# A change to a kernel

A Trainium2 kernel in raw Bass. Each change is traced through the code before it is run; then its result is given, and at the end why.

## The inputs

From the reference program:

~~~python
D_MODEL = 1024
BATCH = 1
SEQ = 1024
DEPTH = 1
GRID_W = 64
CTX_LEN = 256
N_MIXERS = 3
MIX_SHORTCONV = 0
MIX_HYENA = 1
MIX_ATTN = 2
CONV_W = 3
EPS = 1e-6
HY_ORDER = 2
HY_EMB = 33
HY_BANDS = (HY_EMB - 1) // 2
HY_FILTER_HIDDEN = 64
HY_FAST_DECAY = 0.3
HY_SLOW_DECAY = 1.5
HY_TARGET = 1e-2
HEAD_DIM = 128
N_Q_HEADS = D_MODEL // HEAD_DIM
N_KV_HEADS = 2
Q_PER_KV = N_Q_HEADS // N_KV_HEADS
AXIS_DIM = HEAD_DIM // 2
ROPE_THETA = 10000.0
Q_BLOCK = 128
N_EXPERTS = 16
EC_CAPACITY_FACTOR = 2
D_EXPERT = D_MODEL
CHUNK = 64
D_MLSTM = D_MODEL // 2
D_POOL = D_MODEL - D_MLSTM
N_HEADS = 4
HEAD_DIM_2 = D_MLSTM // N_HEADS
CONV_WIDTH = 4
POOL_WINDOWS = (2, 4, 8, 16)
N_POOL_GROUPS = len(POOL_WINDOWS)
POOL_GROUP_DIM = D_POOL // N_POOL_GROUPS
N_EXPERT_GROUPS = 4
EXPERTS_PER_GROUP = 8
N_EXPERTS_2 = N_EXPERT_GROUPS * EXPERTS_PER_GROUP
TOP_K = 2
D_EXPERT_2 = D_MODEL // 2
MOE_BLOCK = 128
COL_U = 0
COL_V = COL_U + D_MLSTM
COL_O = COL_V + D_MLSTM
def setup_inputs(seed=0):
    out = dict(first_inputs(seed))
    for name, value in second_inputs(seed + 1).items():
        if name != "x":
            out[name + "_2"] = value
    return out
def setup_inputs(seed=0):
    import zlib
    import numpy as np
    out = dict(_drawn_inputs(seed))
    spreads = {}
    factors = {'conv_b_2': 2.721,
     'b_igate_2': 64.0,
     'mlstm_norm_g_2': 4.834,
     'b_pool_2': 2.708,
     'b_router_group_2': 12.265,
     'b_router_expert_2': 4.507,
     'final_g_2': 7.713}
    for name, (base, spread) in spreads.items():
        noise = np.random.default_rng([zlib.crc32(name.encode()), seed]).standard_normal(out[name].shape)
        drawn = base * np.exp(spread * noise) if base else spread * noise
        out[name] = jnp.asarray(drawn.astype(out[name].dtype))
    for name, factor in factors.items():
        out[name] = (out[name] * factor).astype(out[name].dtype)
    return out
~~~

## The kernel

This version passes the check below. Parts that the changes do not touch are left out, as marked.

~~~python
from contextlib import ExitStack
import concourse.bass as bass
from concourse import mybir
from concourse.alu_op_type import AluOpType as ALU
F32 = mybir.dt.float32
F32R = mybir.dt.float32r
U32 = mybir.dt.uint32
ACT = mybir.ActivationFunctionType
AX = mybir.AxisListType.X
P = 128
D = 1024
T = 1024
NT = T // P
KD = D // P
# ... lines 15 to 20 left out
CAP1 = 2 * T // E1
E2 = 32
F2 = 512
# ... lines 24 to 30 stand in the diff
    q_mm pm_ready pv hn_tr num_out final_in dve_steps cols_tr mod_mm xn_done
    tr_lo sums_out sums2_out sums_in row_cols row_tr row_copied rows_out rows_here c_here mid_tr tr_mid v_mm pool_steps neg_out mb_in mask_done exp_done small_ready small_exp sq_out intra_out kt_mm kw_out st_mm c_ready hd_out cell_w ov_l last_y last_out m2_row m2_dst rows_known aff_ready halves_out affT_tr m1_xT_lo m1_hid m1_hT_lo if_lo v_odd if_mm pool_mm k_mm k_out s_mm
    hn_ready q_out
"""
class Steps:
    def __init__(self, eng, sem):
        self.eng, self.sem, self.n, self.extra = eng, sem, 0, 0
    def mark(self, ins):
        ins.then_inc(self.sem, 1)
        self.n += 1
    def wait(self):
        self.eng.wait_ge(self.sem, self.extra + self.n)
# ... lines 43 to 63 left out
def build(nc, ctx, io, out, room):
    def sb(name, shape, dt=F32, scope=ctx):
        return scope.enter_context(nc.sbuf_tensor(name, shape, dt))
# ... lines 67 to 76 left out
    rows_dram = dram("rows_dram", [2, 4, D])
    ring = sb("ring", [P, RING, D])
    rows = sb("rows", [P, 2, P])
# ... lines 80 to 97 left out
    xz = sb("xz", [P, KD, T])
    ps = ctx.enter_context(nc.psum_tensor("ps", [P, 8, 512], F32))
    one = ExitStack()
    gate_ffn_row = sb("gate_ffn_row", [P, D], scope=one)
    acc = sb("acc", [P, D], scope=one)
    mixer = ExitStack()
    hH = sb("hH", [P, KD, T], F32R, mixer)
    hL = sb("hL", [P, KD, T], F32R, mixer)
    wH = sb("wH", [P, 3, D], F32R, mixer)
    wL = sb("wL", [P, 3, D], F32R, mixer)
    gate_c = sb("gate_c", [P, T], scope=mixer)
    cv = sb("cv", [P, T + 2], scope=mixer)
    vtmp = sb("vtmp", [P, 2, 512], scope=mixer)
    acc2 = sb("acc2", [P, D], scope=mixer)
    mixer.close()
# ... lines 113 to 120 stand in the diff
    gate_row = sb("gate_row", [P, D], scope=outp)
    gain_row = sb("gain_row", [P, D], scope=outp)
    shift_row = sb("shift_row", [P, D], scope=outp)
    outp.close()
    moe = ExitStack()
# ... lines 126 to 129 left out
    affT = sb("affT", [2 * E1, 2, T // 2], scope=moe)
# ... lines 131 to 167 left out
    final_row = sb("final_row", [P, D], scope=moe)
    otok = sb("otok", [P, 1], U32, moe)
    last_tok = sb("last_tok", [P, 1], U32, moe)
# ... lines 171 to 176 stand in the diff
    tB = sb("tB", [P, T], scope=two)
    num = sb("num", [P, NT, P + 1], scope=two)
# ... lines 179 to 185 left out
    proj = ExitStack()
    gH = sb("gH", [P, KD, T], F32R, proj)
    gL = sb("gL", [P, KD, T], F32R, proj)
    uH = sb("uH", [P, 2, D], F32R, proj)
    uL = sb("uL", [P, 2, D], F32R, proj)
    w_ifH = sb("w_ifH", [P, KD, 36], F32R, proj)
# ... lines 192 to 197 stand in the diff
    kw = ring[:, 7, :]
    pm = [ring[:, 8 + u, :] for u in range(2)]
# ... lines 200 to 209 left out
    S = {}
    for name in SEMS.split():
        S[name] = ctx.enter_context(nc.semaphore(name))
    lines = [
# ... lines 214 to 222 left out
        [("rows_here", 64), ("rows_here_2", 64)],
        [("var_ready", 2), ("var_ready_2", 2), ("hv_ready", 4)],
        [("rstd_ready", 2), ("rstd_ready_2", 2), ("hr_ready", 4)],
        [("split_done", 4 * KD), ("d2_split", 3 * KD)],
        [("split_hi", 4 * KD), ("d2_hi", 3 * KD)],
        [("f_part", 3 * KD), ("d2_part", 16)],
# ... lines 229 to 258 left out
    past = {}
# ... lines 260 to 284 left out
    def summed(b, part):
        return next(SUM_AT[f] + i + 1 for f in range(KD) for i, at in enumerate(SUMS[f]) if at == (b, part, 7))
# ... lines 287 to 299 left out
    def static(q):
        return isinstance(q, int)
# ... lines 302 to 314 left out
    w_in2, w_out2 = (io[n].rearrange("(k p) n -> p k n", p=P) for n in ("w_in_2", "w_out_2"))
    m2_g, m2_u = (io[n].rearrange("e (p k) n -> e p (k n)", p=P) for n in ("w_expert_gate_2", "w_expert_up_2"))
# ... lines 317 to 322 stand in the diff
    def d2_at(m):
        return (m % D2_RING, m // D2_RING) if m < 20 else (m - 16, 0)
    d2_uses = [sum(d2_at(m)[0] == s for m in range(24)) for s in range(RING)]
    used2 = [u + 2 * E1 + d2_uses[s] for s, u in enumerate(used1)]
# ... lines 327 to 364 left out
    def _(sp):
        def ada_chunk(src, q, a, k, j, first=False):
            if not first:
                sp.wait_ge(S["ada_done"], 4 * q + a - ADA_RING + 1)
                if not static(q):
                    settle(sp)
            sp.dma_start(ring[:, SPLIT_RING + a % ADA_RING, :],
                         src[:, k, bass.ds(D * j, D)]).then_inc(ring_in[SPLIT_RING + a % ADA_RING], 16)
        def split_chunk(src, q, m, n, first=False):
            if not first:
                sp.wait_ge(S["split_done"], 6 * q + m - SPLIT_RING + 1)
# ... lines 376 to 378 left out
            sp.dma_start(slot.rearrange("p (k n) -> p k n", n=n) if n < D else slot,
                         src).then_inc(ring_in[m % SPLIT_RING], 16)
        def in_chunks(q, r):
            for p, part in enumerate((1, 2, 0)):
                split_chunk(w_in1[:, :, bass.ds((2 * q + r) * P + part * D, P)], q, 3 * r + p, P,
                            first=static(q) and q == 0)
# ... lines 385 to 415 left out
        def m1_step(q, r):
            e = 2 * q + r
            for c in range(24):
# ... lines 419 to 428 left out
                if c < 16:
                    n, kp = c // 8, (c % 8) // 2
                    src = (moe_g, moe_u)[c % 2][e, :, 2 * kp:2 * kp + 2, 512 * n:512 * n + 512]
                    dst = ring[:, s, :].rearrange("p (k n) -> p k n", k=2)
                else:
                    src, dst = moe_d[e, :, c - 16, :], ring[:, s, :]
                sp.dma_start(dst, src).then_inc(ring_in[s], 16)
        in_pairs(sp, E1, m1_step)
        def d2_chunk(m, src, n):
# ... lines 438 to 445 left out
            sp.dma_start(slot.rearrange("p (k n) -> p k n", n=n) if n < D else slot, src).then_inc(ring_in[s], 16)
        for m in range(4):
            d2_chunk(m, w_in2[:, 2 * m:2 * m + 2, F2:2 * F2], F2)
        for m in range(4, 16):
            first = (0, FIRST_P, FIRST_O)[(m - 4) // 4] + (m % 4) * P
# ... lines 451 to 453 left out
        sp.wait_ge(S["hy_done"], 4)
        sp.wait_ge(S["pool_out"], 4)
        output_stage("_2", x1_tiles)
        def m2_chunk(q, r, c):
# ... lines 458 to 465 left out
            if c < 8:
                src = (m2_g, m2_u)[c % 2][s, :, D * (c // 2):D * (c // 2) + D]
            else:
                src = m2_d[s - 1, :, c - 8, :]
            sp.dma_start(ring[:, slot, :], src).then_inc(ring_in[slot], 16)
# ... lines 471 to 476 left out
        def overflow(b):
            e = sp.value_load(oexp_u[0:1, bass.ds(b, 1)], min_val=0, max_val=E2 - 1)
            for c in range(12):
                sp.wait_ge(S["m2_lo"], 12 * b + 12 * E2 - RING + c + 1 + past["m2_lo"])
                settle(sp)
                if c < 8:
                    src = (m2_g, m2_u)[c // 4][e, :, D * (c % 4):D * (c % 4) + D]
                else:
                    src = m2_d[e, :, c - 8, :]
                sp.dma_start(ring[:, c, :], src).then_inc(ring_in[c], 16)
# ... lines 487 to 490 left out
        for t in range(NT):
            sp.wait_ge(S["final_done"], t + 1)
# ... lines 493 to 496 left out
    def _(pool):
        pool.memset(ones[:], 1.0).then_inc(S["consts"], 1)
        pool.memset(ident[:], 0.0).then_inc(S["consts"], 1)
        pool.memset(neghalf[:], -0.5).then_inc(S["consts"], 1)
        pool.wait_ge(S["consts"], 3)
        pool.affine_select(out=ident[:], in_=ident[:], compare_op=ALU.not_equal, fill=1.0, base=0,
                           pattern=[[-1, P]], channel_multiplier=1).then_inc(S["consts"], 1)
# ... lines 504 to 516 left out
        b_groups, b_experts = (io[n].rearrange("a b -> (a b)").partition_broadcast(P)
                               for n in ("b_router_group_2", "b_router_expert_2"))
        for dst, src in ((w_if[:], w_in2[:, :, 3 * F2:3 * F2 + 8]),
# ... lines 520 to 523 left out
            pool.dma_start(dst, src).then_inc(S["small_in"], 16)
# ... lines 525 to 528 left out
        for part in range(6):
            pool.wait_ge(S["ada_done"], summed(B, part))
# ... lines 531 to 533 left out
                pool.dma_start(sums_dram[part], acc[:]).then_inc(S["sums_out"], 16)
        def store_rows(n, b):
            pool.wait_ge(S["row_copied" + b], 1 + past["row_copied" + b])
# ... lines 537 to 544 stand in the diff
                if static(q) and s == NT:
                    return
                pool.wait_ge(S["x1_done" + b], s + 1 + past["x1_done" + b])
# ... lines 548 to 553 stand in the diff
                if not static(q):
                    settle(pool)
# ... lines 556 to 561 stand in the diff
        store_rows(0, "")
        pool.wait_ge(S["z_done"], KD)
        load_rows(0, "")
        output_stage("", x1_tiles, h2_tiles)
        store_rows(1, "_2")
        def gather(q, r):
# ... lines 568 to 571 left out
            pool.indirect_dma_start(out=xs[r], out_offset=None, in_=h2_dram,
                                    in_offset=bass.IndirectOffsetOnAxis(ap=tok_in[r][:, 0:1], axis=0)
                                    ).then_inc(xs_in[r], 16)
        def add_rows(q, r):
# ... lines 576 to 580 left out
            pool.indirect_dma_start(out=x1_dram, in_=ys[r], in_offset=None, compute_op=ALU.add,
                                    out_offset=bass.IndirectOffsetOnAxis(ap=tok_out[r][:, 0:1], axis=0)
# ... lines 583 to 607 left out
        def head_mask(h):
# ... lines 609 to 616 left out
            pool.dma_start(mB, neg_dram[h].partition_broadcast(P)).then_inc(S["mb_in"], 16)
# ... lines 618 to 620 left out
        def pool_sums(g):
            own, dst = tA[:], xz[:, 4 + g, :]
            pool.wait_ge(S["d2_out"], 5 + g)
            src, span = own, 1
            while span < WINDOWS[g]:
# ... lines 626 to 628 left out
                src, span = to, 2 * span
            return src
        def pool_difference(g, src):
            own, dst = tA[:], xz[:, 4 + g, :]
# ... lines 633 to 635 left out
            pool.tensor_tensor(dst[:, 0:16], edge[:], own[:, 0:16], ALU.subtract).then_inc(S["branch"], 1)
# ... lines 637 to 639 left out
        pool.wait_ge(S["m1_lo"], 24 * E1)
        for dst, name in ((wq, "w_q_2"), (wk, "w_k_2"), (wp[:], "w_pool_2")):
            pool.dma_start(dst, io[name].rearrange("h d e -> d h e")).then_inc(S["cell_w"], 16)
# ... lines 643 to 657 left out
        output_stage("_2", x3_tiles, h4_tiles)
# ... lines 659 to 770 left out
    def _(act):
        act.wait_ge(S["rows_zero"], 1)
        def row_load(b, name):
            first, n = row_at[b][name]
            act.dma_start(rows[first:first + n, b, :], io[name]).then_inc(
# ... lines 776 to 781 left out
        act.wait_ge(S["consts"], 3)
# ... lines 783 to 800 left out
        def normed_row1(t):
            act.wait_ge(S["rstd_ready"], t // 4 + 1)
            act.activation(xz[:, t, :], xz[:, t, :], ACT.Copy, scale=stat[:, 2, t:t + 1]).then_inc(S["xn_done"], 1)
        def split_hi(q, m, dst, freed=None):
# ... lines 805 to 807 left out
            act.activation(dst, ring[:, m % SPLIT_RING, :], ACT.Copy).then_inc(S["split_hi"], 1)
# ... lines 809 to 841 left out
        def f_step(q, r):
            f = 2 * q + r
            act.wait_ge(S["f_part"], 3 * f + 1)
            if not (static(q) and f == 0):
                act.wait_ge(S["cv_done"], f)
            act.activation(gate_c[:].rearrange("p (a b) -> p a b", a=2), ps[:, 0:2, :],
                           ACT.Copy).then_inc(S["c_copied"], 1)
            if r == 0:
                in_splits(q, 1)
# ... lines 851 to 873 stand in the diff
                    token_slice(q, 1) if r == 0 else token_slice(q + 1, 0)
                if not (static(q) and s == 0):
                    act.wait_ge(S["tr2" + b], s + past["tr2" + b])
                    act.activation(h2T[:].rearrange("p (a b) c -> p a (b c)", a=2), ps[:, 4:6, :],
                                   ACT.Copy).then_inc(S["h2T_ready" + b], 1)
# ... lines 879 to 883 left out
        act.wait_ge(S["zs_lo"], NT)
# ... lines 885 to 889 left out
        def m1_split(e, m, waits):
# ... lines 891 to 893 left out
            act.activation(mH[:, m % WSETS, :], ring[:, m % RING, :], ACT.Copy).then_inc(S["m1_hi"], 1)
        def x_hi(e, r, j):
            act.wait_ge(S["m1_xT"], 2 * e + j + 1)
            act.activation(xsH[:, r, 4 * j:4 * j + 4, :].rearrange("p a b -> p (a b)"), ps[:, 6 + j, :],
                           ACT.Copy).then_inc(S["m1_xT_hi"], 1)
        row_copy("_2")
# ... lines 900 to 902 left out
        def m1_step(q, r):
            e = 2 * q + r
            for m in range(24):
# ... lines 906 to 909 left out
                if m == 19 or m == 23:
                    j = m // 23
                    act.wait_ge(S["m1_hT"], 2 * e + j + 1)
                    act.activation(hidH[:, 4 * j:4 * j + 4, :].rearrange("p a b -> p (a b)"), ps[:, 2 * j, :],
                                   ACT.Copy).then_inc(S["m1_hT_hi"], 1)
# ... lines 915 to 919 left out
        def d2_hi(m):
# ... lines 921 to 924 left out
            dst = uH[:, m % 2, :] if m < 16 else woH[:, m - 16, :]
            act.activation(dst, ring[:, s, :], ACT.Copy).then_inc(S["d2_hi"], 1)
# ... lines 927 to 931 left out
        for g in range(2):
            act.activation(w_ifH[:, :, 32 * g:32 * g + 4], w_if[:, :, 4 * g:4 * g + 4], ACT.Copy).then_inc(S["if_hi"], 1)
# ... lines 934 to 937 left out
        for t in range(NT):
# ... lines 939 to 941 left out
            act.activation(tB[:], xz[:, t, :], ACT.Square, accum_out=stat[:, 0, t:t + 1]).then_inc(S["sq_done_2"], 1)
# ... lines 943 to 954 left out
        for i, t in enumerate((4, 6, 0, 2)):
            act.wait_ge(S["v_mm"], 2 * i + 1)
            act.activation(vt[:, t, :, 0:P], ps[:, t, :].rearrange("p (h d) -> p h d", h=4),
                           ACT.Copy).then_inc(S["v_even"], 1)
# ... lines 959 to 978 left out
        def intra_sums(h):
            if h:
                act.wait_ge(S["hn_tr"], h)
            for group, chunks in enumerate(((0, 3), (3, 6), (6, 8))):
                act.wait_ge(S["pv"], 3 * h + group + 1)
                lo, hi = chunks
                act.activation(num[:, lo:hi, :], ps[:, 4 + 2 * (group % 2), 0:(P + 1) * (hi - lo)].rearrange(
                    "p (a b) -> p a b", a=hi - lo), ACT.Copy).then_inc(S["intra_out"], 1)
# ... lines 987 to 989 left out
        def head_queries(h):
            act.wait_ge(S["q_mm"], h + 1)
            act.activation(qT[h % 2].rearrange("p (a b) -> p a b", a=2), ps[:, 4:6, :], ACT.Copy,
                           scale=P ** -0.5).then_inc(S["q_out"], 1)
            act.wait_ge(S["k_mm"], h + 1)
            act.activation(kT.rearrange("p (a b) -> p a b", a=2), ps[:, 6:8, :], ACT.Copy).then_inc(S["k_out"], 1)
        def weighted_keys(h):
            act.wait_ge(S["kt_mm"], h + 1)
            act.wait_ge(S["small_exp"], h + 1)
            for j in range(NT):
                ins = act.activation(kw[:, P * j:P * j + P], ps[:, 4 + j // 4, (j % 4) * P:(j % 4 + 1) * P], ACT.Copy,
# ... lines 1001 to 1006 stand in the diff
                squares(3)
            act.wait_ge(S["d2_part"], m + 1 + past["d2_part"])
            if i < 8:
                if i:
                    act.wait_ge(S["branch"], i)
                act.activation(tA[:].rearrange("p (a b) -> p a b", a=2), pair, ACT.Copy).then_inc(S["d2_out"], 1)
            else:
                act.wait_ge(S["branch"], 8)
# ... lines 1015 to 1021 stand in the diff
                gates()
            if i == 2:
# ... lines 1024 to 1028 left out
                intra_sums(n - 5)
                squares(n - 5)
            if 0 <= n - 3 < 4:
# ... lines 1032 to 1039 stand in the diff
        act.wait_ge(S["route2_b"], 1 + past["route2_b"])
        act.activation(r2[:, 5, :], r2[:, 5, :], ACT.Exp).then_inc(S["route2_exp"], 1)
        act.dma_start(final_row[:], io["final_g_2"].rearrange("a b -> (a b)").partition_broadcast(P)
                      ).then_inc(S["final_in"], 16)
        def m2_hi(q, r, c):
# ... lines 1045 to 1048 left out
            act.activation(mH[:, wset, :], ring[:, slot, :], ACT.Copy).then_inc(S["m2_hi"], 1)
        def x_hi2(e, r, j):
            act.wait_ge(S["m2_xT"], 2 * e + j + 1 + past["m2_xT"])
            act.activation(xsH[:, r, 4 * j:4 * j + 4, :].rearrange("p a b -> p (a b)"), ps[:, 7 - j, :],
                           ACT.Copy).then_inc(S["m2_xT_hi"], 1)
        def y_copy(q, r):
# ... lines 1055 to 1057 left out
            act.activation(ys[r].rearrange("p (a b) -> p a b", a=2), ps[:, 4:6, :], ACT.Copy,
                           scale=slot_w[:, bass.ds(e, 1)]).then_inc(S["m2_y"], 1)
# ... lines 1060 to 1062 left out
        def m2_step(q, r):
            s = 2 * q + r
            for c in range(12):
# ... lines 1066 to 1073 left out
                if c == 8:
                    act.wait_ge(S["m2_hT"], s + past["m2_hT"])
                    act.activation(hidH[:, 0:4, :].rearrange("p a b -> p (a b)"), ps[:, 6, :],
                                   ACT.Copy).then_inc(S["m2_hT_hi"], 1)
# ... lines 1078 to 1085 left out
        def overflow(b):
            used, hi = past["m2_used"] + 12 * E2, past["m2_xT_hi"] + 2 * E2
            for c in range(12):
                if c == 6:
# ... lines 1090 to 1093 left out
                    act.activation(ys[0].rearrange("p (a b) -> p a b", a=2), ps[:, 4:6, :], ACT.Copy,
                                   scale=slot_w[:, bass.ds(b + (E2 - 1), 1)]).then_inc(S["ov_y"], 1)
# ... lines 1096 to 1100 left out
                act.activation(mH[:, c % WSETS, :], ring[:, c, :], ACT.Copy).then_inc(S["m2_hi"], 1)
            for j in range(2):
                act.wait_ge(S["ov_hT"], 2 * b + j + 1 + past["ov_hT"])
                act.activation(hidH[:, 2 * j:2 * j + 2, :].rearrange("p a b -> p (a b)"), ps[:, 6 + j, 0:256],
                               ACT.Copy).then_inc(S["ov_h"], 1)
            for j in range(2):
                act.wait_ge(S["m2_xT"], 2 * b + 2 * E2 + 2 + j + 1 + past["m2_xT"])
                act.activation(xsH[:, 0, 4 * j:4 * j + 4, :].rearrange("p a b -> p (a b)"), ps[:, 2 + j, :],
                               ACT.Copy).then_inc(S["m2_xT_hi"], 1)
# ... lines 1110 to 1113 left out
        for half in range(2):
            act.activation(ys[1][:, 512 * half:512 * half + 512], ps[:, 4 + half, :], ACT.Copy,
                           scale=slot_w[:, bass.ds(blocks + (E2 - 1), 1)]).then_inc(S["last_y"], 1)
# ... lines 1117 to 1121 left out
    def _(dve):
        steps = Steps(dve, S["dve_steps"])
        dve.memset(rows[:], 0.0).then_inc(S["rows_zero"], 1)
        steps.mark(dve.memset(cv[:], 0.0))
        def ada_sum(q, a, k, first, silu_col, acc=acc):
            ada_landed(dve, q, a)
            slot = ring[:, SPLIT_RING + a % ADA_RING, :]
            if first:
                ins = dve.tensor_scalar(acc[:], slot, silu_c[:, silu_col + k:silu_col + k + 1], None, ALU.mult)
            else:
                dve.wait_ge(S["ada_done"], 4 * q + a)
                ins = dve.scalar_tensor_tensor(out=acc[:], in0=slot, scalar=silu_c[:, silu_col + k:silu_col + k + 1],
                                               in1=acc[:], op0=ALU.mult, op1=ALU.add)
            ins.then_inc(S["ada_done"], 1)
        def split_lo(q, m, high, dst):
            dve.wait_ge(S["split_hi"], 6 * q + m + 1)
            dve.tensor_tensor(dst, ring[:, m % SPLIT_RING, :], high.bitcast(F32),
                              ALU.subtract).then_inc(S["split_done"], 1)
# ... lines 1140 to 1151 left out
        dve.wait_ge(S["ada_done"], 2 * KD - 1)
        last_chunk = ring[:, SPLIT_RING + (2 * KD - 1) % ADA_RING, :]
        for half in range(2):
            at = slice(512 * half, 512 * half + 512)
            dve.scalar_tensor_tensor(out=acc2[:, at], in0=last_chunk[:, at], scalar=silu_c[:, KD - 1:KD],
                                     in1=acc2[:, at], op0=ALU.mult, op1=ALU.add
                                     ).then_inc(S[("half_sum", "ada_done")[half]], 1)
# ... lines 1159 to 1169 left out
        def token_lo(g):
# ... lines 1171 to 1180 left out
            at_g = (slice(None), c, slice(half * 512, half * 512 + 512))
            dve.tensor_tensor(hL[at_g], vtmp[:, g % 2, :], hH[at_g].bitcast(F32), ALU.subtract).then_inc(S["tr_lo"], 1)
# ... lines 1183 to 1188 left out
        def sums(f, b):
            for i, (of, part, k) in enumerate(SUMS[f]):
# ... lines 1191 to 1201 left out
        def row_columns(b, name, norm, norm_at):
            steps.mark(dve.tensor_tensor(mod[:, b, 16:48], ps[:, 7, 256 + 48 * b + 16:256 + 48 * b + 48],
                                         col(name, 16, 32), ALU.add))
# ... lines 1205 to 1210 stand in the diff
                dve.wait_ge(S["mod_mm"], 6)
                dve.wait_ge(S["sums2_out"], 64)
                row_columns(0, "ada_b", "norm_g", 8)
            dve.wait_ge(S["f_part"], 3 * f + 2)
            dve.wait_ge(S["c_copied"], f + 1)
            steps.wait()
            dve.tensor_tensor(cv[:, 1:T + 1].rearrange("p (a b) -> p a b", a=2), ps[:, 2:4, :],
# ... lines 1218 to 1220 left out
            steps.mark(dve.tensor_scalar(z, cv[:, 0:T], col("sc_conv", f), None, ALU.mult))
            for tap in (1, 2):
                steps.wait()
                steps.mark(dve.scalar_tensor_tensor(out=z, in0=cv[:, tap:tap + T], scalar=col("sc_conv", f + 8 * tap),
                                                    in1=z, op0=ALU.mult, op1=ALU.add))
            if not last:
# ... lines 1227 to 1236 stand in the diff
        def output_stage(b):
# ... lines 1238 to 1251 stand in the diff
                    slice_lo(q, 1) if r == 0 else slice_lo(q + 1, 0)
                if static(q) and s == NT:
# ... lines 1254 to 1260 stand in the diff
                h2t2, gate2 = (a[:].rearrange("p (a b) -> p a b", a=2) for a in (h2t, gate_row))
                steps.mark(dve.tensor_tensor(h2t2, ps[:, 2 * r:2 * r + 2, :], gate2, ALU.mult))
# ... lines 1263 to 1269 left out
                steps.mark(dve.scalar_tensor_tensor(out=h2t[:], in0=xt[:, r, :], scalar=stat[:, 6, 0:1],
                                                    in1=gain_row[:], op0=ALU.mult, op1=ALU.mult))
                steps.wait()
                dve.tensor_tensor(h2t[:], h2t[:], shift_row[:], ALU.add).then_inc(S["h2_done" + b], 1)
            in_pairs(dve, NT + 1, o_step, steps, 4)
        output_stage("")
        def step(ins):
            steps.mark(ins)
            steps.wait()
        dve.wait_ge(S["rt_done"], NT)
# ... lines 1280 to 1284 left out
        dve.tensor_tensor(lg1[:], lg1[:], by_expert(smax[:, 0, :]), ALU.subtract).then_inc(S["route1"], 1)
# ... lines 1286 to 1288 left out
        for half in range(2):
            own = slice(4 * half, 4 * half + 4)
# ... lines 1291 to 1320 left out
        def m1_split(e, m):
            dve.wait_ge(S["m1_hi"], 24 * e + m + 1)
            dve.tensor_tensor(mL[:, m % WSETS, :], ring[:, m % RING, :], mH[:, m % WSETS, :].bitcast(F32),
                              ALU.subtract).then_inc(S["m1_lo"], 1)
        def x_lo(e, r, j):
            dve.wait_ge(S["m1_xT_hi"], 2 * e + j + 1)
            part = xsH[:, r, 4 * j:4 * j + 4, :].rearrange("p a b -> p (a b)")
            dve.tensor_tensor(xsL[:, r, 4 * j:4 * j + 4, :].rearrange("p a b -> p (a b)"), ps[:, 6 + j, :],
                              part.bitcast(F32), ALU.subtract).then_inc(S["m1_xT_lo"], 1)
        def tokens(e, r, src):
            dve.tensor_copy(tok_in[r][:], slot_tok[:, bass.ds(e, 1)]).then_inc(S["m1_tok"], 1)
# ... lines 1332 to 1369 left out
        def d2_lo(m):
            high, dst = (uH[:, m % 2, :], uL[:, m % 2, :]) if m < 16 else (woH[:, m - 16, :], woL[:, m - 16, :])
# ... lines 1372 to 1440 left out
        def conv_branch(i):
            dve.wait_ge(S["d2_out"], i + 1)
            step(dve.tensor_scalar(xz[:, i, :], tA[:], col("conv_w_2", 12 + i), None, ALU.mult))
            for back in (1, 2, 3):
                ins = dve.scalar_tensor_tensor(out=xz[:, i, back:T], in0=tA[:, 0:T - back],
# ... lines 1446 to 1465 left out
        def chunk_states(h):
            dve.wait_ge(S["small_exp"], h + 1)
            for j in range(NT - 1):
# ... lines 1469 to 1473 left out
                if j == 0:
                    ins = dve.tensor_copy(cst[:, 0, :], new)
                else:
                    ins = dve.scalar_tensor_tensor(out=cst[:, j, :], in0=cst[:, j - 1, :], scalar=sm[:, h % 2, 2, j:j + 1],
# ... lines 1478 to 1480 left out
                else:
                    ins.then_inc(S["c_ready"], 1)
        def chunk_sums(h):
            for group, chunks in enumerate(((1, 2), (3, 4, 5), (6, 7))):
                dve.wait_ge(S["intra_out"], 3 * h + group + 1)
                for j in chunks:
                    ins = dve.scalar_tensor_tensor(out=num[:, j, :], in0=ps[:, 5 + 2 * (group % 2), (P + 1) * (j % 3):(P + 1) * (j % 3 + 1)],
# ... lines 1488 to 1492 left out
                ins.then_inc(S["num_out"], 1)
# ... lines 1494 to 1514 left out
        def pool_back(g):
            bank = 4 + 2 * (g % 2)
            dve.wait_ge(S["pool_mm"], g + 1)
            dve.tensor_scalar(xz[:, 4 + g, :].rearrange("p (a b) -> p a b", a=2), ps[:, bank:bank + 2, :],
                              col("b_pool_2", g), col("pool_scale_2", g), ALU.add, ALU.mult).then_inc(S["pool_out"], 1)
        dve.wait_ge(S["masks"], 7)
        for i in range(12):
# ... lines 1522 to 1528 left out
            if i == 2:
                dve.wait_ge(S["gate_cols"], 1 + past["gate_cols"])
                for j in range(3):
                    src = ps[:, 6, 32 * j:32 * j + 32].rearrange("p (t h) -> p t h", h=4)
                    dve.tensor_copy(gcol[:, j, :, :], src).then_inc(S["gcol_ready"], 1)
# ... lines 1534 to 1553 left out
            if 0 <= n - 5 < 4:
                head_norm(n - 5)
            for g in ((0,), (1, 2), (3,))[i - 8] if 8 <= i < 11 else ():
# ... lines 1557 to 1565 stand in the diff
        dve.wait_ge(S["small_in"], 16 * 8)
        g_logit, best, top, second = lg2[:, :, 0:4], r2[:, 0, :], r2[:, 3, :], r2[:, 4, :]
# ... lines 1568 to 1570 left out
        dve.tensor_tensor(cand[:, :, 0:4], g_logit, by_expert(best, 4), ALU.subtract).then_inc(S["route2_a"], 1)
        def first_hot(dst, v, m, n):
            step(dve.tensor_tensor(dst, v, by_expert(m, n), ALU.is_equal))
            step(dve.scalar_tensor_tensor(out=dst, in0=dst, scalar=-8.0,
                                          in1=iota8[:, 0:n].unsqueeze(1).to_broadcast([P, NT, n]),
                                          op0=ALU.mult, op1=ALU.add))
            step(dve.tensor_reduce(r2[:, 6, :], dst, AX, ALU.min))
            step(dve.tensor_tensor(dst, dst, by_expert(r2[:, 6, :], n), ALU.is_equal))
# ... lines 1579 to 1589 left out
        dve.tensor_tensor(r2[:, 5, :], second, top, ALU.subtract).then_inc(S["route2_b"], 1)
# ... lines 1591 to 1652 left out
        def tokens2(e, r):
            dve.tensor_copy(tok_in[r][:], tokc[:, bass.ds(e, 1)]).then_inc(S["m2_tok"], 1)
# ... lines 1655 to 1745 left out
    def _(pe):
        def three(outs, high, low, rhs, start, stop):
            for o, (rh, rl) in zip(outs, rhs):
                pe.matmul(o, high, rh, start=start, stop=False)
                pe.matmul(o, high, rl, start=False, stop=False)
            for o, (rh, _) in zip(outs, rhs):
                last = pe.matmul(o, low, rh, start=False, stop=stop)
            return last
# ... lines 1754 to 1758 left out
        pe.wait_ge(S["consts"], 4)
        pe.wait_ge(S["c_here"], 32)
        pe.transpose(ps[:, 6, 0:16], rows[0:16, 0, :], ident[0:16, 0:16]).then_inc(S["cols_tr"], 1)
# ... lines 1762 to 1773 left out
        pe.wait_ge(S["ada_done"], KD)
# ... lines 1775 to 1778 left out
        for b in range(2):
            pe.transpose(ps[:, 4, b * P:(b + 1) * P], rows[:, b, :], ident[:]).then_inc(S["cols_tr"], 1)
        for c in range(KD):
            if c == 0:
                pe.wait_ge(S["half_sum"], 1)
            if c == KD // 2:
                pe.wait_ge(S["ada_done"], 2 * KD)
            last = pe.matmul(ps[:, 7, 264 + c:265 + c], acc2[:, c * P:(c + 1) * P], ones[:, 0:1], start=True, stop=True)
        last.then_inc(S["mod_mm"], 1)
        after = {(0, 0): 4, (0, 1): 5, (0, 2): 6, (0, 3): 7, (0, 4): 8, (0, 5): 9, (0, 6): 10, (0, 7): 11,
                 (1, 1): 12, (1, 3): 13, (1, 5): 14, (1, 7): 15}
        for p in range(3):
            pe.wait_ge(S["split_done"], p + 1)
# ... lines 1792 to 1797 left out
        def f_step(q, r):
            f = 2 * q + r
            for p in range(3):
                if static(q) and f == 0:
                    for k in range(KD):
                        last = first_part(p, 1, k)
                    last.then_inc(S["f_part"], 1)
                    continue
                pe.wait_ge(S["split_done"], 3 * f + p + 1)
                pe.wait_ge(S[("c_copied", "cv_done", "z_done")[p]], f)
                for k in range(KD):
                    last = three([ps[:, 2 * p + h, :] for h in range(2)],
# ... lines 1810 to 1812 left out
                last.then_inc(S["f_part"], 1)
                if p == 0 and not static(q):
                    pe.wait_ge(S["ada_done"], 24 * q + 12 * r + 8)
                    settle(pe)
                    sum_columns(2 * q + r - 1)
        def row_transpose(b):
            name = ("", "_2")[b]
# ... lines 1820 to 1823 left out
        def output_stage(b, router, width):
            def o_step(q, r):
                s = 2 * q + r
                first, final = static(q) and s == 0, static(q) and s == NT
                def transposes():
                    pe.wait_ge(S["h2_done" + b], s + past["h2_done" + b])
                    for c in range(KD):
                        last = pe.transpose(ps[:, 4 + c // 4, (c % 4) * P:(c % 4 + 1) * P], h2t[:, c * P:(c + 1) * P],
# ... lines 1832 to 1848 stand in the diff
                else:
                    transposes()
                if first:
                    return
                pe.wait_ge(S["h2T_ready" + b], s + past["h2T_ready" + b])
                for k in range(KD):
                    last = pe.matmul(ps[:, 6, bass.ds((s - 1) * width, width)], h2T[:, k, :], router[:, k, :],
                                     start=(k == 0), stop=(k == KD - 1))
                last.then_inc(S["rt_done" + b], 1)
# ... lines 1858 to 1894 left out
        def m1_step(q, r):
            e = 2 * q + r
            first = static(q) and e == 0
            pe.wait_ge(S["m1_xT_lo"], 2 * e + 2)
            for m in range(24):
                pe.wait_ge(S["m1_lo"], 24 * e + m + 1)
# ... lines 1901 to 2118 left out
        def m2_step(q, r):
            s = 2 * q + r
            first, final = static(q) and s == 0, static(q) and s == E2
# ... lines 2122 to 2216 left out
~~~

## The check

Each version is built for the chip and then run in the instruction-level simulator with its race detector on. The run must end, and the outputs must be finite and agree with the reference within bounds. A version can fail by a data race, a semaphore race, a deadlock, NaN or inf, wrong values, a read of memory that it has not written, or a refusal by the build. The simulator fills memory that was never written with NaN and refuses most reads of bytes that still belong to an earlier tile. The race detector takes semaphore waits and drains, with what follows from them, as order. Queue order serves between TensorE's matmuls and transposes, except in the row-tile case below; on another engine it does not order a compute instruction's write after an earlier compute instruction's read, whatever the distance. It also counts as data races, when nothing orders them, two engines on one PSUM bank and 32-partition quadrant, reads included; two matmuls from different row tiles of one tiling mode into one bank and quadrant; and two Pool instructions in which different Q7 cores both read or both write the same 16 partitions, the cores being counted from each operand's start partition. A wait on an engine's compute instruction covers its earlier compute instructions. Most reads of SBUF or PSUM bytes last written under another tensor's name are refused, padding included.

## Change 1, to the kernel above

~~~diff
--- before.py
+++ after.py
@@ -24,7 +24,7 @@
 NR2 = 4 + E2
 SEMS = """
     h2_done x1_done var2 rstd2 h2_out y_ready zs_hi tr2 h2T_ready sq2 zs_lo
-    rt_done wait_passed ada_done split_done z_done m1_lo hy_done pool_out m2_y final_done consts
+    rt_done wait_passed ada_done split_done z_done z_rest hy_rest z_early z_early_lo og_rest m1_lo hy_done pool_out m2_y final_done consts
     masks var_ready rstd_ready stored m1_tok m1_y_done rows_zero rows_in small_in
     silu_ready half_sum sq_done mod_ready tr_ready tr_hi split_hi f_part cv_done c_copied route1 e1_exp m1_used m1_hi
     m1_xT m1_xT_hi slots_ready m1_silu m1_hT m1_hT_hi if_zero gate_in if_hi v_even gate_exp branch d2_out uc_ready
@@ -113,8 +113,7 @@
     outp = ExitStack()
     woH = sb("woH", [P, KD, D], F32R, outp)
     woL = sb("woL", [P, KD, D], F32R, outp)
-    zsH = sb("zsH", [P, 2, KD, P], F32R, outp)
-    zsL = sb("zsL", [P, 2, KD, P], F32R, outp)
+    zs = sb("zs", [P, 2, 2, KD, P], F32R, outp)
     xt = sb("xt", [P, 2, D], scope=outp)
     h2t = sb("h2t", [P, D], scope=outp)
     h2T = sb("h2T", [P, KD, P], scope=outp)
@@ -171,6 +170,9 @@
     row_of = sb("row_of", [P, NBLK], U32, moe)
     moe.close()
     one.close()
+    first = ExitStack()
+    zs2 = sb("zs2", [P, 2, KD, P], F32R, first)
+    first.close()
     two = ExitStack()
     vt = sb("vt", [P, NT, 4, P + 1], scope=two)
     tA = sb("tA", [P, T], scope=two)
@@ -192,6 +194,7 @@
     w_ifL = sb("w_ifL", [P, KD, 36], F32R, proj)
     proj.close()
     two.close()
+    zsH, zsL = ({"": zs[:, 0, u], "_2": zs2[:, u]} for u in range(2))
     negM = num[0:4].rearrange("p a b -> p (a b)")[:, 0:T]
     qT = [ring[:, 4 + u, :] for u in range(2)]
     kT = ring[:, 6, :]
@@ -317,6 +320,7 @@
     m2_d = io["w_expert_down_2"].rearrange("e (k p) n -> e p k n", p=P)
     x3_tiles = x3_dram.rearrange("(t p) d -> p t d", p=P)
     h4_tiles = h4_dram.rearrange("(t p) d -> p t d", p=P)
+    LAST_Z = {"": KD - 1, "_2": 3}
     FIRST_O, FIRST_P = 2 * F2, 3 * F2 + 8
     WINDOWS = (2, 4, 8, 16)
     D2_RING = 4
@@ -537,8 +541,12 @@
             pool.dma_start(rows_dram[n].rearrange("a (c p) -> (a c) p", p=P), rowsT[:]).then_inc(S["rows_out" + b], 16)
         def load_rows(n, b):
             pool.wait_ge(S["rows_out" + b], 16 + past["rows_out" + b])
-            for row, dst in enumerate((gate_row, shift_row, gain_row, gate_ffn_row)):
+            for row, dst in enumerate((gate_row, shift_row, gain_row)):
                 pool.dma_start(dst[:], rows_dram[n, row].partition_broadcast(P)).then_inc(S["rows_here" + b], 16)
+            if b == "":
+                load_ffn_row(n, b)
+        def load_ffn_row(n, b):
+            pool.dma_start(gate_ffn_row[:], rows_dram[n, 3].partition_broadcast(P)).then_inc(S["rows_here" + b], 16)
         def output_stage(b, residual_out, normed_out):
             def o_step(q, r):
                 s = 2 * q + r
@@ -548,6 +556,8 @@
                 if not static(q):
                     settle(pool)
                 pool.dma_start(residual_out[:, s, :], xt[:, r, :]).then_inc(x1_out[r], 16)
+                if b == "_2" and static(q) and s == 0:
+                    load_ffn_row(1, b)
                 pool.wait_ge(S["var2" + b], s + 1 + past["var2" + b])
                 pool.tensor_tensor(stat[:, 6, 0:1], stat[:, 5, 0:1], neghalf[:, 0:1], ALU.pow).then_inc(S["rstd2" + b], 1)
                 pool.wait_ge(S["h2_done" + b], s + 1 + past["h2_done" + b])
@@ -556,6 +566,7 @@
                 pool.dma_start(normed_out[:, s, :], h2t[:]).then_inc(S["h2_out" + b], 16)
                 pool.wait_ge(S["h2_out" + b], 16 * s + 16 + past["h2_out" + b])
             in_pairs(pool, NT + 1, o_step)
+            pool.wait_ge(S["rows_here" + b], 64 + past["rows_here" + b])
             for u in range(2):
                 pool.wait_ge(x1_out[u], 16 * NT // 2 + XT_PAST[b])
             pool.sem_inc(S["stored"], 1)
@@ -851,23 +862,38 @@
             elif not (static(q) and q == 3):
                 in_splits(q + 1, 0)
         in_pairs(act, KD, f_step)
+        def first_slice(b, slices, sem):
+            if len(slices) == 1:
+                act.wait_ge(S["z_done" if b == "" else "hy_done"], KD if b == "" else 4)
+            k, n = slices[0], len(slices)
+            act.activation(zsH[b][:, k:k + n, :], xz[:, k:k + n, 0:P], ACT.Copy).then_inc(S[sem], 1)
         def row_copy(b):
             act.wait_ge(S["row_tr" + b], 1 + past["row_tr" + b])
             act.activation(rowsT[:], ps[0:32, 6, 0:P], ACT.Copy).then_inc(S["row_copied" + b], 1)
+        act.wait_ge(S["z_done"], KD - 1)
+        act.wait_ge(S["f_part"], 3 * KD - 1)
+        first_slice("", range(KD - 1), "z_early")
         row_copy("")
-        act.wait_ge(S["z_done"], KD)
         def output_stage(b):
             def token_slice(q, r):
                 t = 2 * q + r
                 if not (static(q) and t < 2):
                     act.wait_ge(S["y_ready" + b], t - 1 + past["y_ready" + b])
-                act.activation(zsH[:, r, :, :], xz[:, :, bass.ds(t * P, P)], ACT.Copy).then_inc(S["zs_hi" + b], 1)
-            token_slice(0, 0)
+                if static(q) and t == 1:
+                    act.wait_ge(S["z_rest" if b == "" else "hy_rest"], 2)
+                act.activation(zs[:, r, 0], xz[:, :, bass.ds(t * P, P)], ACT.Copy).then_inc(S["zs_hi" + b], 1)
             for k in range(KD):
                 if b == "":
                     split_hi(4, k, woH[:, k, :], (S["f_part"], 3 * KD) if k == 0 else None)
                 else:
+                    if k == 3:
+                        act.wait_ge(S["hy_rest"], 2)
                     d2_hi(16 + k)
+                if k == 0:
+                    first_slice(b, (LAST_Z[b],), "zs_hi" + b)
+                    if b == "_2":
+                        act.activation(tB[:, P:512], ps[:, 2, P:512], ACT.Sigmoid).then_inc(S["og_rest"], 1)
+                        act.activation(tB[:, 512:T], ps[:, 3, :], ACT.Sigmoid).then_inc(S["og_rest"], 1)
             def o_step(q, r):
                 s = 2 * q + r
                 if not (static(q) and s >= NT - 1):
@@ -1001,6 +1027,11 @@
                                      scale=sm[:, h % 2, 0, j:j + 1])
             ins.then_inc(S["kw_out"], 1)
         for i in range(12):
+            if i == 11:
+                act.wait_ge(S["hy_done"], 3)
+                act.wait_ge(S["pool_out"], 4)
+                first_slice("_2", range(0, 3), "z_early")
+                first_slice("_2", range(4, KD), "z_early")
             m, pair, n = 4 + i, ps[:, 2 * (i % 2):2 * (i % 2) + 2, :], i + 1
             if i == 7:
                 intra_sums(3)
@@ -1015,7 +1046,10 @@
                 if i >= 10:
                     act.wait_ge(S["hy_done"], i - 9)
                 og = (tA, tB)[i % 2]
-                act.activation(og[:].rearrange("p (a b) -> p a b", a=2), pair, ACT.Sigmoid).then_inc(S["d2_out"], 1)
+                if i < 11:
+                    act.activation(og[:].rearrange("p (a b) -> p a b", a=2), pair, ACT.Sigmoid).then_inc(S["d2_out"], 1)
+                else:
+                    act.activation(og[:, 0:P], ps[:, 2, 0:P], ACT.Sigmoid).then_inc(S["d2_out"], 1)
             if 6 + i < 16:
                 d2_hi(6 + i)
             if i == 0:
@@ -1032,8 +1066,6 @@
                 head_queries(n - 3)
                 weights_exp(n - 3)
                 weighted_keys(n - 3)
-        act.wait_ge(S["hy_done"], 4)
-        act.wait_ge(S["pool_out"], 4)
         output_stage("_2")
         act.wait_ge(S["route2_a"], 1 + past["route2_a"])
         act.activation(cand[:, :, 0:4], cand[:, :, 0:4], ACT.Exp).then_inc(S["route2_exp"], 1)
@@ -1205,6 +1237,15 @@
             steps.wait()
             dve.scalar_tensor_tensor(out=mod[:, b, 32:40], in0=mod[:, b, 32:40], scalar=1.0, in1=col(norm, norm_at, 8),
                                      op0=ALU.add, op1=ALU.mult).then_inc(S["row_cols" + ("", "_2")[b]], 1)
+        def first_rest(b, slices, early):
+            k, n = slices[0], len(slices)
+            if early:
+                dve.wait_ge(S["z_early"], early)
+            else:
+                dve.wait_ge(S["zs_hi" + b], 1 + past["zs_hi" + b])
+            ins = dve.tensor_tensor(zsL[b][:, k:k + n, :], xz[:, k:k + n, 0:P], zsH[b][:, k:k + n, :].bitcast(F32),
+                                    ALU.subtract)
+            ins.then_inc(S["z_early_lo" if early else "zs_lo" + b], 1)
         for f in range(KD):
             last = f == KD - 1
             if last:
@@ -1227,10 +1268,15 @@
                 for p in range(2):
                     split_lo(0, 3 * f + 3 + p, wH[:, p, :], wL[:, p, :])
             sums(f, A)
+            if last:
+                first_rest("", range(KD - 1), 1)
             steps.wait()
             dve.wait_ge(S["f_part"], 3 * f + 3)
             z2 = z.rearrange("p (a b) -> p a b", a=2)
-            dve.tensor_tensor(z2, z2, ps[:, 4:6, :], ALU.mult).then_inc(S["z_done"], 1)
+            if last:
+                dve.tensor_tensor(z[:, 0:P], z[:, 0:P], ps[:, 4, 0:P], ALU.mult).then_inc(S["z_done"], 1)
+            else:
+                dve.tensor_tensor(z2, z2, ps[:, 4:6, :], ALU.mult).then_inc(S["z_done"], 1)
             if not last:
                 split_lo(0, 3 * f + 5, wH[:, 2, :], wL[:, 2, :])
             sums(f, B)
@@ -1238,14 +1284,24 @@
             def slice_lo(q, r):
                 t = 2 * q + r
                 dve.wait_ge(S["zs_hi" + b], t + 1 + past["zs_hi" + b])
-                dve.tensor_tensor(zsL[:, r, :, :], xz[:, :, bass.ds(t * P, P)], zsH[:, r, :, :].bitcast(F32),
+                dve.tensor_tensor(zs[:, r, 1], xz[:, :, bass.ds(t * P, P)], zs[:, r, 0].bitcast(F32),
                                   ALU.subtract).then_inc(S["zs_lo" + b], 1)
-            slice_lo(0, 0)
             for k in range(KD):
                 if b == "":
                     split_lo(4, k, woH[:, k, :], woL[:, k, :])
                 else:
                     d2_lo(16 + k)
+                if k == 0:
+                    first_rest(b, (LAST_Z[b],), 0)
+                if k == 1:
+                    rows, src = xz[:, LAST_Z[b], :], ps[:, 4:6, :]
+                    if b == "_2":
+                        dve.wait_ge(S["og_rest"], 2)
+                        src = tB[:].rearrange("p (a b) -> p a b", a=2)
+                    dve.tensor_tensor(rows[:, P:512], rows[:, P:512], src[:, 0, P:512], ALU.mult
+                                      ).then_inc(S["z_rest" if b == "" else "hy_rest"], 1)
+                    dve.tensor_tensor(rows[:, 512:T], rows[:, 512:T], src[:, 1, :], ALU.mult
+                                      ).then_inc(S["z_rest" if b == "" else "hy_rest"], 1)
             def o_step(q, r):
                 s = 2 * q + r
                 if not (static(q) and s >= NT - 1):
@@ -1254,7 +1310,7 @@
                     return
                 dve.wait_ge(S["y_ready" + b], s + 1 + past["y_ready" + b])
                 if static(q) and s == 0:
-                    dve.wait_ge(S["rows_here" + b], 64 + past["rows_here" + b])
+                    dve.wait_ge(S["rows_here" + b], (64 if b == "" else 48) + past["rows_here" + b])
                 else:
                     dve.wait_ge(S["tr2" + b], s + past["tr2" + b])
                     dve.wait_ge(S["h2_out" + b], 16 * s + past["h2_out" + b])
@@ -1557,9 +1613,16 @@
                 pool_back(g)
             if i >= 8:
                 h = i - 8
-                dve.wait_ge(S["d2_out"], i + 1)
+                if h < 3:
+                    dve.wait_ge(S["d2_out"], i + 1)
                 dve.wait_ge(S["hd_out"], h + 1)
-                dve.tensor_tensor(xz[:, h, :], xz[:, h, :], (tA, tB)[i % 2][:], ALU.mult).then_inc(S["hy_done"], 1)
+                if h == 3:
+                    first_rest("_2", range(0, 3), 2)
+                    first_rest("_2", range(4, KD), 3)
+                    dve.wait_ge(S["d2_out"], i + 1)
+                at_h = slice(0, P if h == 3 else T)
+                dve.tensor_tensor(xz[:, h, at_h], xz[:, h, at_h], (tA, tB)[i % 2][:, at_h], ALU.mult
+                                  ).then_inc(S["hy_done"], 1)
         output_stage("_2")
         dve.wait_ge(S["rt_done_2"], NT + past["rt_done_2"])
         dve.wait_ge(S["stored"], 2)
@@ -1832,17 +1895,23 @@
                                             ident[:])
                     last.then_inc(S["tr2" + b], 1)
                 if not final:
-                    pe.wait_ge(S["zs_lo" + b], s + 1 + past["zs_lo" + b])
+                    zh, zl = (zsH[b], zsL[b]) if first else (zs[:, r, 0], zs[:, r, 1])
+                    if first:
+                        pe.wait_ge(S["z_early_lo"], 1 if b == "" else 3)
+                    else:
+                        pe.wait_ge(S["zs_lo" + b], s + 1 + past["zs_lo" + b])
                     if not (static(q) and s < 2):
                         pe.wait_ge(S["x1_done" + b], s - 1 + past["x1_done" + b])
                     for k in range(KD):
                         if k == 6 and not first:
                             transposes()
+                        if first and k == LAST_Z[b]:
+                            pe.wait_ge(S["zs_lo" + b], 1 + past["zs_lo" + b])
                         if first and b == "":
                             pe.wait_ge(S["split_done"], 3 * KD + k + 1)
                         if first and b == "_2":
                             pe.wait_ge(S["d2_split"], 16 + k + 1 + past["d2_split"])
-                        last = three([ps[:, 2 * r + n, :] for n in range(2)], zsH[:, r, k, :], zsL[:, r, k, :],
+                        last = three([ps[:, 2 * r + n, :] for n in range(2)], zh[:, k, :], zl[:, k, :],
                                      [(woH[:, k, 512 * n:512 * n + 512], woL[:, k, 512 * n:512 * n + 512])
                                       for n in range(2)], k == 0, k == KD - 1)
                     last.then_inc(S["y_ready" + b], 1)
~~~

### Trace

1. The hunks, in order.
 - SEMS: five names added (z_rest, hy_rest, z_early, z_early_lo, og_rest).
 - Tensors: zsH/zsL merge into zs [P,2,2,KD,P]; zs2 [P,2,KD,P] is placed at the base of `one`; two dicts map each stage's first slice.
 - LAST_Z: 7 and 3.
 - Pool: the gate_ffn_row load of "_2" moves after the first x1 store; a rows_here wait is added before `stored`.
 - ACT: first_slice, z_early, partial sigmoids, and removal of the hy_done 4 and pool_out 4 waits.
 - DVE: first_rest, partial last products, z_rest/hy_rest, and the rows_here_2 target of 48.
 - PE: the first output tile reads the dict slices under finer waits.

2. Layout, in bytes from the base of `one`. gate_ffn_row is 0..4096 and acc 4096..8192; mixer and outp start at 8192. In outp, woH is 8192..40960, woL 40960..73728, zs 73728..90112 and xt 90112..98304. In mixer, hH and hL end at 73728, wH is 73728..86016 and wL 86016..98304. zs has the size of the old pair, so later tensors keep their places. zs2 is 8192 bytes, exactly gate_ffn_row plus acc, and `first` closes before `two` opens. In `two`, vt is 8*4*129*4 = 16512 bytes, tA 16512..20608, tB 20608..24704. No peak grows.

3. Does the early slice of "" overwrite live weights? zs[:,0,0] lies on wH part 0 and zs[:,0,1] on wH part 1. ACT waits `f_part` 3*KD-1 = 23, and PE reaches 23 after parts 0 and 1 of f=7. Part 2 (81920..86016) lies under zs[:,1], whose writer is token t=1. That follows `split_hi(4, 0, ...)`, which is given (f_part, 24). The one early threshold is exactly high enough for the bytes it frees.

4. Data for it: xz[:,0:7,0:128] needs z_done 7, and ACT waits KD-1. DVE's `first_rest("", range(7), 1)` waits z_early 1, which also orders its reads of xz after its own writes. f=7 then multiplies columns 0:128 and z_done becomes 8. ACT's first_slice for k=7 waits 8, then zs_hi = 1; DVE makes zs_lo = 1. The rest writes columns 128:512 and 512:1024, giving z_rest 2, and ACT waits for that before t=1. zs_hi then reaches 2, as slice_lo expects. Totals stay NT, so `past` holds.

5. Could the delayed read of ps banks 4,5 by the z_rest products meet PE? The first "" tile writes banks 0,1 and tile 1 banks 2,3; banks 4,5 come with transposes after h2_done 1, a DVE increment later than those products. A wait on it covers them. Banks 0,1 were read by ACT's c_copied copy before z_early, and PE waits z_early_lo 1, which descends from it. No bank is shared.

6. A cycle in ""? ACT z_early needs f_part 23 and z_done 7; DVE then waits f_part 24, which PE reaches from z_done 7 and split_done without z_early. ACT's z_done 8 wait follows split_hi(4,0), which needs f_part 24. The chain runs forward.

7. zs2 over vt: ACT writes at i=11 after hy_done 3 and pool_out 4. ACT had waited pv 12 in intra_sums(3) at i=7. The DVE increment hy_done 3 (i=10) follows head_norm(3) (i=7), so head 3's sums and states, hence PE's other reads of vt, are behind it; the bodies of those helpers are partly left out. zs2 starts at 0 and woH at 8192, so they do not collide.

8. z_early becomes 2 for slices 0..2 and 3 for 4..7. DVE waits 2 and 3, then z_early_lo is 3, PE's target. Slice 3 comes from the LAST_Z path: DVE multiplies xz[:,3,0:128], hy_done 4, ACT first_slice, zs_hi_2 1, DVE zs_lo_2 1, and PE waits at k==3. Both halves of zs2 are fully written before any read. At i=11 ACT waits hy_done 3, needing d2_out 11 and hd_out 3; neither visibly depends on ACT's i=11.

9. The removed waits: does d2_hi(16) now write too early? woH k=0 is 8192..12288, inside vt, covered by step 7. k=1 and up follow first_slice's hy_done 4 wait. k=2 is 16384..20480, on vt's tail and tA; the last tA product is h=2. k=3 starts at 20480 and meets tB at 20608; ACT waits hy_rest 2 just before it. The last tB reads are exactly the two hy_rest products.

10. tB's late halves: ACT writes them after k=0. Earlier readers of those bytes ended at h=1 (hy_done 2, waited at i=11). DVE waits og_rest 2 at its k=1; ACT's k=3 waits for DVE's k=1 work; DVE's k=1 needs ACT's k=0 and k=1. No loop. Banks 2,3 are read by these sigmoids while PE's first tile writes 0,1; tile 1 needs zs_lo_2 2, descending from ACT's t=1 copy after og_rest. Banks 0,1 were last read by the i=10 sigmoid, before z_early 2.

11. gate_ffn_row over zs2: Pool issues the load at s=0 after x1_done_2 1, behind y_ready_2 1, thus behind PE's reads. Does the shared rows_here_2 allow an ambiguous 48? Three DMAs are issued; the fourth waits on x1_done_2, which DVE raises only after its 48 wait. Pool later waits 64 before `stored`, and DVE waits stored 2 before the later expert stage. The direct uses of gate_ffn_row are left out.

12. Slot reuse: t=2 writes zs[:,0] after y_ready 1 in both stages. PE picks zs[:, r, ...] for s>=1. Operands keep their dtypes; ACT and DVE may read PSUM, and no PSUM write is new. Local `rows` in DVE's output_stage hides the outer tensor; no printed line there uses that tensor. Five semaphores are added against the 256 on the core, of which some are reserved; the full count is not formed from the printed lines.

13. Nothing tested leads to a failure. The riskiest access is woH row 3 over tB, closed by `act.wait_ge(S["hy_rest"], 2)`; next is zs2 over vt, closed by hy_done 3 with pv 12. Residual doubt rests in left-out lines. The forecast is a pass.

Verdict before the run: it passes the check (chance of passing: 82 in 100).

### Result

The version passed the check. It also gave the right result on a Trainium2 chip.

## Why change 1 passed

A near version failed with a data race:

~~~text
RaceCondition: Single-core race (core 0)
WRITE(gate_ffn_row) without proper synchronization with prior op WRITE(zs2) which is Activation instruction #808, but this WRITE is only synchronized with Activation instructions through #806. The current op is SDMA packets on SWDGE queue 0 (qPoolDynamic) engines 0,1,2,3,4,5,6,7,8,9,10,11,12,13,14,15 (#80 on engine 0).
Prior Instruction I-3519 : ACT Activation wait:S[y_ready]>=9 out=[dt.float32r@zs2_set:[[2048, 128], [1, 1024]]] in=[dt.float32@xz_set+256:[[8192, 128], [1024, 8], [1, 128]], 0, 1, 0] func=ActivationFunctionType.Copy  update:S[zs_hi]++1
[cut]
~~~

From that version to this one (the hunks that bear on the fault; 2 others are left out):

~~~diff
--- before.py
+++ after.py
@@ -195,5 +195,5 @@
     proj.close()
     two.close()
-    zsH, zsL = ({"": [zs[:, r, u] for r in range(2)], "_2": [zs2[:, u], zs[:, 1, u]]} for u in range(2))
+    zsH, zsL = ({"": zs[:, 0, u], "_2": zs2[:, u]} for u in range(2))
     negM = num[0:4].rearrange("p a b -> p (a b)")[:, 0:T]
     qT = [ring[:, 4 + u, :] for u in range(2)]
@@ -882,5 +882,5 @@
                 if static(q) and t == 1:
                     act.wait_ge(S["z_rest" if b == "" else "hy_rest"], 2)
-                act.activation(zsH[b][r], xz[:, :, bass.ds(t * P, P)], ACT.Copy).then_inc(S["zs_hi" + b], 1)
+                act.activation(zs[:, r, 0], xz[:, :, bass.ds(t * P, P)], ACT.Copy).then_inc(S["zs_hi" + b], 1)
             for k in range(KD):
                 if b == "":
@@ -1285,5 +1285,5 @@
                 t = 2 * q + r
                 dve.wait_ge(S["zs_hi" + b], t + 1 + past["zs_hi" + b])
-                dve.tensor_tensor(zsL[b][r], xz[:, :, bass.ds(t * P, P)], zsH[b][r].bitcast(F32),
+                dve.tensor_tensor(zs[:, r, 1], xz[:, :, bass.ds(t * P, P)], zs[:, r, 0].bitcast(F32),
                                   ALU.subtract).then_inc(S["zs_lo" + b], 1)
             for k in range(KD):
@@ -1896,4 +1896,5 @@
                     last.then_inc(S["tr2" + b], 1)
                 if not final:
+                    zh, zl = (zsH[b], zsL[b]) if first else (zs[:, r, 0], zs[:, r, 1])
                     if first:
                         pe.wait_ge(S["z_early_lo"], 1 if b == "" else 3)
@@ -1911,5 +1912,5 @@
                         if first and b == "_2":
                             pe.wait_ge(S["d2_split"], 16 + k + 1 + past["d2_split"])
-                        last = three([ps[:, 2 * r + n, :] for n in range(2)], zsH[b][r][:, k, :], zsL[b][r][:, k, :],
+                        last = three([ps[:, 2 * r + n, :] for n in range(2)], zh[:, k, :], zl[:, k, :],
                                      [(woH[:, k, 512 * n:512 * n + 512], woL[:, k, 512 * n:512 * n + 512])
                                       for n in range(2)], k == 0, k == KD - 1)
~~~

The easiest place to break is `zs2`, which lies on the bytes of `gate_ffn_row` and `acc`. In stage "_2" Pool refills `gate_ffn_row` at s = 0, right after its x1 store, so by then nobody may still use `zs2`.

In the near version the dict gave "_2" the pair `[zs2[:, u], zs[:, 1, u]]`, and `token_slice` wrote `zsH[b][r]`. Every even token slice therefore went to `zs2`. The instruction in the message is the t = 2 copy: it waits `y_ready` >= 9, which is 8 of the first stage plus t - 1 = 1, and reads xz from offset 256 = 2 * 128. Pool's load was ordered with ACT only through #806, while this copy is #808. The rule that decides, two writes of the same bytes that nothing orders, comes from the check and the message.

Now the later slices use `act.activation(zs[:, r, 0], ...)` and `zs[:, r, 1]`, and PE takes `zs2` only under `if first`. The load waits for `x1_done_2` 1. DVE waits `y_ready_2` 1 before that tile's work, and PE raises it on the last matmul that reads `zs2`. The line that raises `x1_done_2` is left out, so its exact place is likely rather than shown.

The trace in hindsight. The forecast was right. Step 11 decided it, placing the `gate_ffn_row` load "behind PE's reads", together with step 12, where t=2 writes `zs[:,0]` and PE reads `zs[:, r, ...]` for s>=1. Step 13 ranked woH row 3 over tB as riskier; the near version's run shows the fault at `zs2`.

One sentence of step 8 is false: "Both halves of zs2 are fully written before any read." PE may read slice 0 after `z_early_lo` 3 while slice 3 is still unwritten, and it waits `zs_lo_2` 1 only at k == 3. Each slice is written before its own read, which is what the check needs, so the forecast is not affected.

Steps 7 and 11 rested partly on left-out lines: the helper bodies that read vt, the direct uses of `gate_ffn_row`, and the line that raises `x1_done_2`. Step 12 did not form the semaphore total. The simulator pass settles these doubts for the check: no race over vt or `gate_ffn_row`, and the semaphores fit. The separate chip run gave the right result.

To carry over. When a buffer laid over another tensor serves only the first tile of a loop, check that every later write and read by tile parity goes elsewhere, and that the refill of the other tensor waits for a signal that follows the buffer's last reader.
